# A change to a kernel

A Trainium2 kernel in Tile. Each change is traced through the code before it is run; then its result is given, and at the end why.

## The inputs

From the reference program:

~~~python
D_MODEL = 1024
BATCH = 1
SEQ = 256
DEPTH = 4
CHUNK = 64
N_MIXERS = 3
N_A = (DEPTH + 2) // 3
N_B = (DEPTH + 1) // 3
N_C = DEPTH // 3
D_FF = 2816
EPS = 1e-6
NEG_INF = -1e30
HEADS_A = 16
HEAD_DIM_A = D_MODEL // HEADS_A
LEFT_CHUNKS = 8
BAND = (LEFT_CHUNKS + 1) * CHUNK
REL_CLIP = 128
GMLP_CHUNK = 128
D_GATE = D_MODEL
GMLP_GROUPS = 8
GMLP_GROUP_DIM = D_GATE // GMLP_GROUPS
HEADS_C = 8
HEAD_DIM_C = D_MODEL // (2 * HEADS_C)
Q_BLOCK = 128
kernel_name = 'hybrid_streaming_interleaved_block'
_drawn_inputs = setup_inputs
def setup_inputs(seed: int = 0) -> dict:
    key = jax.random.key(seed)
    ks = jax.random.split(key, 20)
    def nrm(k, shape, scale):
        return jax.random.normal(k, shape, jnp.float32) * scale
    D = D_MODEL
    return {
        'x': nrm(ks[0], (BATCH, SEQ, D), 1.0),
        'norm_g': 1.0 + nrm(ks[1], (DEPTH, 6, D), 0.05),
        'ff1_w_in': nrm(ks[2], (DEPTH, D, 2 * D_FF), D ** -0.5),
        'ff1_w_out': nrm(ks[3], (DEPTH, D_FF, D), D_FF ** -0.5),
        'ff2_w_in': nrm(ks[4], (DEPTH, D, 2 * D_FF), D ** -0.5),
        'ff2_w_out': nrm(ks[5], (DEPTH, D_FF, D), D_FF ** -0.5),
        'a_w_qkv': nrm(ks[6], (N_A, D, 3 * D), D ** -0.5),
        'a_rel_bias': nrm(ks[7], (N_A, HEADS_A, 2 * REL_CLIP + 1), 0.5),
        'a_w_o': nrm(ks[8], (N_A, D, D), D ** -0.5),
        'b_w_in': nrm(ks[9], (N_B, D, 2 * D_GATE), D ** -0.5),
        'b_ln_g': 1.0 + nrm(ks[10], (N_B, D_GATE), 0.05),
        'b_ln_b': nrm(ks[11], (N_B, D_GATE), 0.05),
        'b_w_s': nrm(ks[12], (N_B, GMLP_GROUPS, GMLP_CHUNK, GMLP_CHUNK), GMLP_CHUNK ** -0.5),
        'b_b_s': 1.0 + nrm(ks[13], (N_B, GMLP_GROUPS, GMLP_CHUNK), 0.1),
        'b_w_o': nrm(ks[14], (N_B, D_GATE, D), D_GATE ** -0.5),
        'c_w_qkv': nrm(ks[15], (N_C, D, 3 * D), D ** -0.5),
        'c_lambda': nrm(ks[16], (N_C, 4, HEAD_DIM_C), 0.1),
        'c_subln_g': 1.0 + nrm(ks[17], (N_C, 2 * HEAD_DIM_C), 0.05),
        'c_w_o': nrm(ks[18], (N_C, D, D), D ** -0.5),
    }
def setup_inputs(seed=0):
    import zlib
    import numpy as np
    out = dict(_drawn_inputs(seed))
    spreads = {}
    factors = {'b_ln_g': 3.789, 'b_ln_b': 3.65}
    for name, (base, spread) in spreads.items():
        noise = np.random.default_rng([zlib.crc32(name.encode()), seed]).standard_normal(out[name].shape)
        drawn = base * np.exp(spread * noise) if base else spread * noise
        out[name] = jnp.asarray(drawn.astype(out[name].dtype))
    for name, factor in factors.items():
        out[name] = (out[name] * factor).astype(out[name].dtype)
    return out
~~~

## The kernel

This version passes the check below. Parts that the changes do not touch are left out, as marked.

~~~python
import math
from contextlib import ExitStack
import concourse.bass as bass
import concourse.tile as tile
from concourse import mybir
from concourse._compat import with_exitstack
from concourse.masks import make_identity
F32 = mybir.dt.float32
BF16 = mybir.dt.bfloat16
F32R = mybir.dt.float32r
AF = mybir.ActivationFunctionType
ALU = mybir.AluOpType
AX = mybir.AxisListType
P = 128
D = 1024
S = 256
DEPTH = 4
KD = D // P
DFF = 2816
NJ = DFF // P
# ... lines 21 to 27 left out
PIECE = 1024
SLOTS = 8
MASKED = -1e30
FAR = 1e32
WARM = 19
PUMP = 2
def _order(ks):
    steps = [(k, low) for k in ks for low in (False, True)]
    for i in range(1, len(steps) - 1, 2):
        steps[i], steps[i + 1] = steps[i + 1], steps[i]
    return steps
# ... lines 39 to 44 stand in the diff
def encoder_trunk_kernel(
    ctx: ExitStack,
    tc: tile.TileContext,
    x_t: bass.AP,
    gains: bass.AP,
    w: bass.AP,
    a_bias: bass.AP,
    b_ln_g: bass.AP,
    b_ln_b: bass.AP,
    b_ws: bass.AP,
    b_bs: bass.AP,
# ... lines 56 to 58 left out
):
    nc = tc.nc
    const = ctx.enter_context(tc.tile_pool(name="const", bufs=1))
    wpool = ctx.enter_context(tc.tile_pool(name="wpool", bufs=3))
    act = ctx.enter_context(tc.tile_pool(name="act", bufs=1))
    tmp = ctx.enter_context(tc.tile_pool(name="tmp", bufs=2))
    small = ctx.enter_context(tc.tile_pool(name="small", bufs=2))
    pp = ctx.enter_context(tc.tile_pool(name="pp", bufs=3, space=bass.MemoryType.PSUM))
    pst = ctx.enter_context(tc.tile_pool(name="pst", bufs=2, space=bass.MemoryType.PSUM))
# ... lines 68 to 70 left out
    class Stream:
        def __init__(self):
            self.pieces = {}
            self.raws = []
            self.now = 0
            self.split_next = 0
            self.allowed = SLOTS
            self.held = True
            self.pending = None
        def load(self):
            c = len(self.raws)
            raw = wpool.tile([P, WC], F32, tag="raw", name="w_raw")
            self.raws.append(raw)
            if c > 1:
                nc.sync.dma_start(raw, w[c])
        def split(self):
            i = self.split_next
            self.split_next += 1
            while len(self.raws) <= i // 2:
                self.load()
            raw = self.raws[i // 2][:, (i % 2) * PIECE:(i % 2 + 1) * PIECE]
            hi = wpool.tile([P, PIECE], F32R, tag="hi", name="w_hi", bufs=SLOTS)
            lo = wpool.tile([P, PIECE], F32R, tag="lo", name="w_lo", bufs=SLOTS)
            if i == 0:
                for a in range(0, PIECE, PIECE // 2):
                    self.high(raw, hi, slice(a, a + PIECE // 2))
                    self.low(raw, hi, lo, slice(a, a + PIECE // 2))
# ... lines 98 to 104 left out
        def high(self, raw, hi, cols):
            nc.scalar.copy(hi[:, cols], raw[:, cols])
        def low(self, raw, hi, lo, cols):
            nc.vector.tensor_tensor(lo[:, cols], raw[:, cols], hi[:, cols].bitcast(F32), op=ALU.subtract)
        def settle(self):
            if self.pending:
                self.low(*self.pending)
                self.pending = None
        def pump(self, most=None):
            while not self.held and self.split_next < min(self.allowed, 2 * w.shape[0]) and most != 0:
                self.split()
                most = most and most - 1
        def peek(self, ahead=0):
            if self.now + ahead == self.split_next - 1:
                self.settle()
            return self.pieces[self.now + ahead]
        def done(self, n=1, most=None):
            for _ in range(n):
                del self.pieces[self.now]
                self.now += 1
                self.allowed += 1
            self.pump(most)
        def hold(self):
            self.settle()
            self.held = True
        def resume(self, most):
            self.held = False
            self.pump(most)
    W = Stream()
# ... lines 134 to 140 left out
    turn = [False]
    def product2(o, wh, wl, x, ks, at, start, stop):
        turn[0] = not turn[0]
        for low in (False, True) if turn[0] else (True, False):
            for i, k in enumerate(ks):
                nc.tensor.matmul(
                    o[:, 0:S] if low else o, (wl if low else wh)[:, at + i, :], x(k)[:, 0, :] if low else x(k),
                    start=(start and i == 0 and low != turn[0]), stop=(stop and k == ks[-1] and low == turn[0]),
                    skip_group_check=True,
                )
    def pair():
        return pp.tile([P, 2, 512], F32, tag="pp", name="pp_t")
    def bank():
        return pst.tile([P, 512], F32, tag="pst", name="pst_t")
    xr = act.tile([P, KD, S], F32, tag="xr", name="xr")
    g_sb = const.tile([P, DEPTH, 6, KD], F32, name="g_sb")
    nc.scalar.dma_start(g_sb, gains)
    W.load()
    def load_x(a, b):
        nc.sync.dma_start(xr[:, a:b, :], x_t[:, a:b, :])
    def load_w(c, a, b):
        nc.sync.dma_start(W.raws[c][:, a:b], w[c][:, a:b])
# ... lines 163 to 168 left out
    W.load()
# ... lines 170 to 176 left out
    ones = const.tile([P, 2], F32, name="ones")
    nc.vector.memset(ones, 1.0)
    eps_t = const.tile([P, 1], F32, name="eps_t")
    nc.vector.memset(eps_t, EPS)
    eps2_t = const.tile([P, 1], F32, name="eps2_t")
    nc.vector.memset(eps2_t, EPS * EPS)
    for i in (1, 5):
        nc.vector.tensor_scalar_mul(g_sb[:, :, i, :], g_sb[:, :, i, :], 0.5)
    class Warm:
        def __init__(self):
            self.ps = pair()
# ... lines 188 to 191 left out
    def column_sums(ps, sq, first, last):
        for h in range(2):
            nc.tensor.matmul(
                ps[:, h:h + 1], sq[:, h * P:(h + 1) * P], ones[:, 0:1],
                start=(first and h == 0), stop=(last and h == 1), skip_group_check=True,
            )
    def inv_sqrt(src, bias, n, scale):
        sd = small.tile([P, n], F32, tag=f"sd{n}", name="sd")
        nc.scalar.activation(sd, src, AF.Sqrt, bias=bias, scale=scale)
        r = small.tile([P, n], F32, tag=f"rs{n}", name="rs")
        nc.vector.reciprocal(r, sd)
        return r
    def spread(col, ps):
        nc.tensor.matmul(ps, col.broadcast_to([P, P]), ident, start=True, stop=True)
    def spread2(r):
        ps = bank()
# ... lines 208 to 213 stand in the diff
            self.h, self.l = self.x[:, :, 0, :], self.x[:, :, 1, :]
            acc = tmp.tile([P, 2, S], F32, tag="sqacc", name="sqacc", bufs=1)
            self.acc, self.squares = acc, 0
# ... lines 217 to 222 stand in the diff
                    update.multiply(a, b)
                    update.add(a, b)
                    self.high(gain, a, b)
                    if b - a > 1:
                        for x in behind:
                            self.low(gain, *x)
                        behind = []
                    behind.append((a, b))
                    if a == 0:
                        self.square(6)
                self.low(gain, a, b)
                W.resume(1)
                W.settle()
                for a in (4, 0, 2):
                    self.square(a)
# ... lines 238 to 243 stand in the diff
        def begin(self, gain):
            for k in range(KD):
                self.high(gain, k, k + 1)
                self.low(gain, k, k + 1)
                if k == 0:
                    W.split()
            for i in range(3):
                W.split()
                W.settle()
# ... lines 253 to 261 stand in the diff
            self.squares += 1
            if self.squares == 1:
                return
            if self.squares > 2:
# ... lines 266 to 275 stand in the diff
            ps = bank()
            column_sums(ps, self.acc[:, 0, :], True, True)
            self.tok = inv_sqrt(ps[:, 0:2], eps_t, 2, 1.0 / D)
            nc.scalar.preload_act_table(func)
        def sums_spread(self, func):
            ps = bank()[:, 0:S]
            nc.tensor.matmul(ps, ones[:, 0:1].broadcast_to([P, P]), self.acc[:, 0, :], start=True, stop=True)
            self.bc = tmp.tile([P, S], F32, tag="rbc", name="rbc", bufs=1)
            nc.scalar.activation(self.bc, ps, AF.Sqrt, bias=eps_t, scale=1.0 / D)
            nc.scalar.preload_act_table(func)
            nc.vector.reciprocal(self.bc, self.bc)
        def spread(self):
            ps = spread2(self.tok)
            self.bc = tmp.tile([P, S], F32, tag="rbc", name="rbc", bufs=1)
            nc.scalar.copy(self.bc, ps)
    class Branch:
        def __init__(self, gain, n=None, ahead=None):
            self.gain, self.n, self.ahead, self.yg = gain, n, ahead, None
        def joined(self, d, o):
            if d == 0:
                self.yg = act.tile([P, KD, S], F32, tag="yg", name="yg")
            share = tmp.tile([P, 2, S], F32, tag="upd", name="share")[:, 0, :]
            nc.scalar.copy(share, o[:, S:2 * S])
            nc.vector.tensor_tensor(self.yg[:, d, :], o[:, 0:S], share, op=ALU.add)
            self.tile_done(d, self.yg[:, d, :])
        def tile_done(self, d, ps):
            if d == 0:
                self.acc = tmp.tile([P, S], F32, tag="ysq", name="ysq", bufs=1)
                if not self.yg:
                    self.yg = act.tile([P, KD, S], F32, tag="yg", name="yg")
            sq = tmp.tile([P, S], F32, tag="sq1", name="sq1") if d > 0 else self.acc
            nc.scalar.activation(sq, ps, AF.Square)
            nc.scalar.activation(self.yg[:, d, :], ps, AF.Copy, scale=self.gain[:, d:d + 1])
            if d == KD - 1:
                self.ss = bank()
                column_sums(self.ss, self.acc, True, False)
                self.fill = self.ahead or Warm()
                if self.ahead:
                    self.ahead.begin()
                self.fill(2)
                column_sums(self.ss, sq, False, True)
            elif d > 0:
                nc.vector.tensor_tensor(self.acc, self.acc, sq, op=ALU.add)
            elif self.n:
# ... lines 320 to 325 stand in the diff
            fb = spread2(f)
# ... lines 327 to 335 stand in the diff
            nc.vector.scalar_tensor_tensor(
                dst[:, 1, :], src, scale, dst[:, 0, :].bitcast(F32), op0=ALU.mult, op1=ALU.subtract
            )
        def x_parts(self, i):
            if 0 <= i < len(self.ks):
                d = self.ks[i]
                if i % 2 == 0:
                    tag = {"tag": "qk"} if i < 4 else {"tag": "sqacc", "bufs": 1}
                    self.xs = tmp.tile([P, 2 if i < 4 else 1, 2, S], F32R, name="ahead", **tag)
                self.x[d] = self.xs[:, i % 2]
                self.parts(self.x[d], xr[:, d, :], self.gain[:, d:d + 1])
        def tile_done(self, d, yg):
            for k in YLATE.get(d, ()) if self.late else (d,):
                if k in self.ks:
                    tag = {"tag": "hf", "bufs": 3} if self.ks.index(k) < 3 else {"tag": "gs"}
                    self.y[k] = tmp.tile([P, 2, S], F32R, name="ahead", **tag)
                    self.parts(self.y[k], yg[:, k, :], self.gain[:, k:k + 1])
        def begin(self):
# ... lines 354 to 363 stand in the diff
                        self.todo.append((o, w_, x, first, last and o is self.share))
# ... lines 365 to 397 stand in the diff
        n = math.prod(shape)
        return t[:, 0:n].rearrange("p (a b) -> p a b", a=shape[0]) if len(shape) > 1 else t[:, 0:n]
    def pairs(tag, n):
        return act.tile([P, LARGE[tag]], F32R, tag=tag, name=tag)[:, 0:2 * n * S].rearrange("p (k m s) -> p k m s", k=n, m=2)
    def blocks(piece):
        return [part.rearrange("p (k c) -> p k c", k=KD) for part in piece]
    def project_pair(n, together, between=lambda piece: None, finish=lambda ps: None, most=2, warm=None):
        if together:
            ps = n.ahead.ps
            ws = [blocks(W.peek(i)) for i in range(4)]
            for k, low in JOIN:
                for i in range(4):
                    if i == 0 and k in n.ahead.ks:
                        continue
                    o = ps[:, i // 2, i % 2 * S:(i % 2 + 1) * S]
                    for part in ws[i][:1] if low else ws[i]:
                        nc.tensor.matmul(
                            o, part[:, k, :], n.x[:, k, int(low), :],
                            start=((k, low) == JOIN[0] and i == 2 and part is ws[i][0]), stop=((k, low) == JOIN[-1]),
                            skip_group_check=True,
                        )
            n.ahead.join()
            W.done(4, 2)
        else:
            ps = pair()
            for i in range(4):
                wh, wl = blocks(W.peek())
                o = ps[:, i // 2, i % 2 * S:(i % 2 + 1) * S]
                passes = ((wh, 0), (wh, 1), (wl, 0))
                if i == 0:
                    order = [(k, m) for k in range(KD) for m in range(3)]
                else:
                    order = [(k, m) for m in range(3) for k in range(KD)]
                for at, (k, m) in enumerate(order):
                    part, low = passes[m]
                    nc.tensor.matmul(o, part[:, k, :], n.x[:, k, low, :], start=(at == 0), stop=(at == 3 * KD - 1))
# ... lines 434 to 438 left out
                W.done(1, most)
        return ps
    def project_apart(n, between, finish, most=2):
        for i in range(4):
            if i % 2 == 0:
                ps = pair()
            wh, wl = blocks(W.peek())
            product2(ps[:, i % 2, :], wh, wl, lambda k: n.x[:, k], range(KD), 0, True, True)
# ... lines 447 to 449 left out
            W.done(1, most)
    def ffn(l, which, update, ahead):
        n = Normed(update, g_sb[:, l, 4 * which, :])
        hs = [(a, pairs(tag, n)) for tag, a, n in (("l1", 16, 6), ("l0", 12, 4), ("h1", 8, 4), ("h0", 0, 8))]
        def hidden(k, n=1):
            a, t = next((a, t) for a, t in hs if k >= a)
            return t[:, k - a:k - a + n]
        first = l == 0 and which == 0
        steps = []
        def step():
            if steps:
                steps.pop(0)()
        def gate(jp, gates, ups):
            gs = tmp.tile([P, 2, S], F32, tag="gs", name="gs")
            nc.vector.tensor_tensor(gs, gates, n.bc.unsqueeze(1).broadcast_to([P, 2, S]), op=ALU.mult)
            nc.scalar.activation(gs, gs, AF.Silu)
            hf = tmp.tile([P, 2, S], F32, tag="hf", name="hf", bufs=3)
            h = hidden(2 * jp, 2)
            hh, hl = h[:, :, 0, :], h[:, :, 1, :]
            def high():
                nc.vector.tensor_tensor(hf, ups, gs, op=ALU.mult)
                nc.scalar.copy(hh, hf)
            steps.extend((high, lambda: nc.vector.tensor_tensor(hl, hf, hh.bitcast(F32), op=ALU.subtract)))
# ... lines 473 to 482 left out
        def finish(jp):
            def at(e, ps):
                if e == 0:
                    at.t = tmp.tile([P, 2, 2, S], F32, tag="qk", name="gu")
                share = tmp.tile([P, 2, S], F32, tag="upd", name="share")
                nc.scalar.copy(share, ps[:, :, S:2 * S])
                nc.vector.tensor_tensor(at.t[:, e], ps[:, :, 0:S], share, op=ALU.add)
                if e == 1:
                    while steps:
                        step()
                    gate(jp, at.t[:, :, 0, :], at.t[:, :, 1, :])
            return at
        for jp in range(NJ // 2):
            if jp == 0:
                held = project_pair(n, not first, **(dict(most=1, warm=Warm()) if first else {}))
# ... lines 498 to 506 stand in the diff
            while k < NJ:
                wh, wl = blocks(W.peek())
                ks = range(k, min(k + KD - b, NJ))
                k += len(ks)
                (product2 if apart else product)(
                    o if apart else o[:, 0:S], wh, wl, lambda i: hidden(i)[:, 0], ks, b, ks[0] == 0, k == NJ
                )
                b += len(ks)
                if b == KD:
                    if d == KD - 1 and k == NJ:
                        W.hold()
                    step()
                    W.done()
                    b = 0
            if apart:
                br.joined(d, o)
            else:
# ... lines 524 to 529 stand in the diff
        ws = [blocks(W.peek(e)) for e in range(4)]
        os = [ps[:, e, 0:S] for ps in (pair(), pair()) for e in range(2)]
        for k, low in ORDER:
            if not low:
                between(k)
            x = parts(k)
            for (wh, wl), o in zip(ws, os):
                for part in (wh,) if low else (wh, wl):
                    nc.tensor.matmul(
                        o, part[:, k, :], x[:, int(low), :], start=(k == 0 and part is wh and not low),
                        stop=(k == KD - 1 and low), skip_group_check=True,
                    )
            if low and k >= PUMP:
                W.pump(1)
        W.settle()
        for d in range(4):
            br.tile_done(d, os[d])
        W.done(4, 1)
        for d in range(4, KD):
            o = pair()[:, 0, 0:S]
            wh, wl = blocks(W.peek())
            product(o, wh, wl, parts, range(KD), 0, True, True)
            if d == KD - 1:
                W.hold()
                W.done()
            br.tile_done(d, o)
            if d < KD - 1:
                W.done(1, 1)
        return br.finish()
    def joined(early, outs):
        def parts(k, n=None):
            x = (early if k < 4 else outs)[0]
            return x[:, k % 4] if n is None else [x[:, k % 4:k % 4 + n, m, :] for m in range(2)]
# ... lines 563 to 597 stand in the diff
        nc.vector.tensor_tensor(
            qk, ps.rearrange("p e (u t) -> p (e u) t", u=2), n.bc.unsqueeze(1).broadcast_to([P, 4, S]), op=ALU.mult
        )
        return qk
    def scores(q, k):
        sc = pair()
        for n, (qt, kt) in enumerate(BLOCKS):
            for m in range(2):
                rows = slice(m * 64, (m + 1) * 64)
                nc.tensor.matmul(
                    sc[:, m, n * P:(n + 1) * P], q[rows, qt * P:(qt + 1) * P], k[rows, kt * P:(kt + 1) * P],
# ... lines 609 to 611 left out
    def soft_exp(s, scale):
# ... lines 613 to 615 left out
        if scale != 1.0:
            nc.vector.tensor_scalar_mul(nm, nm, scale)
        sums = small.tile([P, 2, 2], F32, tag="sums", name="sums")
        e = tmp.tile([P, 2, 3 * P], F32, tag="hf", name="ex", bufs=3)
        for m in range(2):
            for qt, cols in ((0, slice(0, P)), (1, slice(P, 3 * P))):
                nc.scalar.activation(
                    e[:, m, cols], s[:, m, cols], AF.Exp, bias=nm[:, m, qt:qt + 1], scale=scale,
                    accum_out=sums[:, m, qt:qt + 1],
                )
        return e, sums
    def inverse(sums):
        r = small.tile([P, 2, 2], F32, tag="rsum", name="rsum")
        nc.vector.reciprocal(r, sums)
        return r
    def transpose_probs(p, dst):
        ps = bank()
        for blk, at in ((0, 0), (2, 1), (1, 2)):
# ... lines 634 to 641 stand in the diff
            if j == 0:
                n.sums(AF.Exp)
                v_done(0, ps_v)
            if j == 1:
                n.spread()
            if j == 2:
                prepare()
        def finish(t):
            probs[t] = pending.pop(t)()
        def quarter(i, j):
            if j == 0:
                sc.extend(scores(qk[i][:, 2 * e, :], qk[i][:, 2 * e + 1, :]) for e in range(2))
            if j in (1, 2) and i > 0:
                transposes(2 * i - 3 + j, probs.pop(2 * i - 3 + j))
            if j in (0, 1):
                pending[2 * i + j] = softmax(2 * i + j, sc.pop(0))
# ... lines 658 to 664 left out
        last = KD // 2 - 1
        for i in range(last):
            project_pair(n, False, lambda j: quarter(i, j), scaled(i + 1))
        def late(j):
            if j == 0:
                sc.extend(scores(qk[last][:, 2 * e, :], qk[last][:, 2 * e + 1, :]) for e in range(2))
            if j < 2:
                transposes(2 * last - 2 + j, probs.pop(2 * last - 2 + j))
            if j == 0:
                for t in (2 * last, 2 * last + 1):
                    pending[t] = softmax(t, sc.pop(0))
            mix(j)
            if j == 0:
                W.settle()
            if j == 1:
                finish(2 * last)
            if j == 3:
                finish(2 * last + 1)
        wide.done = lambda: v_done(1, wide.ps)
        wide.run(late, 0, soon)
        def rest(e):
            transposes(2 * last + e, probs.pop(2 * last + e))
        return rest
    def mixer_a(l, i, update):
        n = Normed(update, g_sb[:, l, 2, :])
        ahead = Ahead(g_sb[:, l, 4, :], late=True)
# ... lines 691 to 694 left out
        t = act.tile([P, 2, 3 * P], F32, tag="yg", name="pt")
# ... lines 696 to 705 left out
            s = tmp.tile([P, 2, 3 * P], F32, tag="gs", name="s")
# ... lines 707 to 725 left out
        def v_done(c, ps):
            for t in range(2):
                nc.scalar.activation(v[:, t, c * 512:(c + 1) * 512], ps[:, t, :], AF.Copy, scale=n.tok[:, t:t + 1])
        early, outs = [], []
        def apply(tp):
            ps = pair()
            for e in range(2):
                for m in range(2):
                    h = 2 * (tp + e) + m
                    rows, cols = slice(m * 64, (m + 1) * 64), slice(h * 64, (h + 1) * 64)
                    nc.tensor.matmul(ps[rows, e, 0:S], v[:, 0, cols], pt[h][:, 0:S], start=True, stop=False)
                    nc.tensor.matmul(ps[rows, e, P:S], v[:, 1, cols], pt[h][:, S:3 * P], start=False, stop=True)
            return ps[:, :, 0:S]
        parts = joined(early, outs)
        def split(tp, src):
            oh, ol = parts(tp, 2)
            nc.scalar.copy(oh, src)
            nc.vector.tensor_tensor(ol, src, oh.bitcast(F32), op=ALU.subtract)
        def mix(j):
            if j == 0:
                early.append(pairs("l0", 4))
            if j in (0, 2):
                split(j, apply(j))
        def between(k):
            ahead.x_parts(k)
            if k == 0:
                outs.append(act.tile([P, KD, 2, S], F32R, tag="xp", name="op")[:, 0:4])
            if k == 1:
                late(0)
            if k == 2:
                late(1)
# ... lines 757 to 761 left out
        late = attention(n, softmax, transposes, v_done, mix)
        return project_out(parts, l, between, ahead)
    def mixer_b(l, i, update):
        n = Normed(update, g_sb[:, l, 2, :])
        ahead = Ahead(g_sb[:, l, 4, :], late=True)
        v = large("l0", (2, D))
        mb = large("l1", (4, D))
        lng, lnb = mb[:, 0, :], mb[:, 1, :]
        bs, ws = [mb[:, a, :].rearrange("p (g t) -> p g t", g=KD) for a in (2, 3)]
        nc.scalar.dma_start(ws, b_ws[i])
        nc.scalar.dma_start(lng, b_ln_g[i].unsqueeze(0).broadcast_to([P, D]))
        nc.scalar.dma_start(lnb, b_ln_b[i].unsqueeze(0).broadcast_to([P, D]))
        nc.scalar.dma_start(mb[:, 2, :], b_bs[i].unsqueeze(0).broadcast_to([P, D]))
        nc.gpsimd.affine_select(
            ws, ws, pattern=[[0, KD], [1, P]], compare_op=ALU.is_ge, fill=0.0, base=0, channel_multiplier=-1
        )
        st = small.tile([P, 2, 2, 6], F32, tag="bnst", name="bnst", bufs=1)
        mv = small.tile([P, 2, 2], F32, tag="mv", name="mv", bufs=1)
        def v_done(c, ps):
# ... lines 781 to 788 stand in the diff
        def between(q):
            if q == 0:
                n.sums(AF.Gelu)
                W.settle()
            if q == 1:
                v_done(0, ps_v)
            if q == 2:
                n.spread()
        wide.done = lambda: v_done(1, wide.ps)
        wide.run(between, 1)
        for t in range(2):
            nc.vector.bn_aggr(mv[:, t, :], st[:, t, :, :])
        r = inv_sqrt(mv[:, :, 1], eps_t, 2, 1.0)
        nc.scalar.preload_act_table(AF.Gelu)
        us = act.tile([P, KD, S], F32, tag="yg", name="us")
# ... lines 804 to 806 left out
        def split(jp):
            js = slice(2 * jp, 2 * jp + 2)
            nc.vector.tensor_tensor(y[:, js, :], y[:, js, :], us[:, js, :], op=ALU.mult)
            nc.scalar.copy(oh[:, js, :], y[:, js, :])
            nc.vector.tensor_tensor(ol[:, js, :], y[:, js, :], oh[:, js, :].bitcast(F32), op=ALU.subtract)
        def normalise(t):
            for scalar, op0, tensor, op1 in (
                (mv[:, t, 0:1], ALU.subtract, lng, ALU.mult), (r[:, t:t + 1], ALU.mult, lnb, ALU.add)
            ):
                nc.vector.scalar_tensor_tensor(v[:, t, :], v[:, t, :], scalar, tensor, op0=op0, op1=op1)
        def mix(jp):
            ps = pair()
            for e in range(2):
                g = 2 * jp + e
                for t in range(2):
                    nc.tensor.matmul(
                        ps[:, e, t * P:(t + 1) * P], v[:, t, g * P:(g + 1) * P], ws[:, g, :], start=True, stop=True
                    )
            for e in range(2):
                g = 2 * jp + e
                nc.vector.tensor_tensor(
                    y[:, g, :].rearrange("p (n t) -> p n t", n=2), ps[:, e, 0:S].rearrange("p (n t) -> p n t", n=2),
                    bs[:, g:g + 1, :].broadcast_to([P, 2, P]), op=ALU.add,
                )
        W.settle()
        for t in range(2):
            normalise(t)
        for jp in range(KD // 2):
            ps = pair()
            for e in range(2):
                wh, wl = blocks(W.peek())
                product(ps[:, e, 0:S], wh, wl, lambda k: n.x[:, k], range(KD), 0, True, True)
                if e == 1:
                    u = us[:, 2 * jp:2 * jp + 2, :]
                    nc.vector.tensor_tensor(u, ps[:, :, 0:S], n.bc.unsqueeze(1).broadcast_to([P, 2, S]), op=ALU.mult)
# ... lines 842 to 858 left out
    def mixer_c(l, i, update):
        n = Normed(update, g_sb[:, l, 2, :])
        ahead = Ahead(g_sb[:, l, 4, :], late=True)
# ... lines 862 to 892 left out
            s = tmp.tile([P, 2, 3 * P], F32, tag="gs", name="s")
# ... lines 894 to 916 left out
        def apply(g):
            ps = pair()[:, :, 0:2 * P]
            for t in range(2):
                for e in range(2):
                    cols = slice((2 * g + e) * P, (2 * g + e + 1) * P)
# ... lines 922 to 925 left out
            sq = tmp.tile([P, 2, 2 * P], F32, tag="upd", name="sqo")
# ... lines 927 to 930 left out
        def summed(g):
            cols = slice(4 * g, 4 * g + 4)
            nc.vector.reduce_sum(ss[:, cols], squares[g][0].rearrange("p t (e c) -> p (t e) c", e=2), axis=AX.X)
            eps = eps_s.rearrange("p g t e -> p (g t e)")
            nc.vector.tensor_tensor(ss[:, cols], ss[:, cols], eps[:, cols], op=ALU.add)
        def normed(g):
            r = inv_sqrt(ss[:, 4 * g:4 * g + 4], 0.0, 4, 1.0 / P)
            r = r.rearrange("p (t e) -> p t e", t=2).unsqueeze(3).broadcast_to([P, 2, 2, P])
            src, og = [x.rearrange("p t (e c) -> p t e c", e=2) for x in (squares[g][1], o[:, g])]
            nc.vector.tensor_tensor(og, src, r, op=ALU.mult)
        squares = {}
        parts = joined(early, outs)
        def split(g):
            ps = bank()
# ... lines 945 to 949 left out
            nc.scalar.activation(oh, ps, AF.Copy, scale=sub_g)
            nc.vector.scalar_tensor_tensor(ol, ps, sub_g, oh.bitcast(F32), op0=ALU.mult, op1=ALU.subtract)
# ... lines 952 to 962 left out
        def between(k):
            ahead.x_parts(k)
            if k == 0:
                outs.append(act.tile([P, KD, 2, S], F32R, tag="xp", name="op")[:, 0:4])
            if k == 1:
                late(0)
                apply(2)
                split(1)
            if k == 2:
                late(1)
                summed(2)
                normed(2)
            if k == 3:
                apply(3)
                summed(3)
                split(2)
                normed(3)
            if k == 5:
                split(3)
        ss = small.tile([P, 16], F32, tag="sso", name="sso", bufs=1)
        late = attention(n, softmax, transposes, v_done, mix, prepare, lambda: split(0))
        return project_out(parts, l, between, ahead)
# ... lines 985 to 991 stand in the diff
    for a in range(0, KD, 2):
        if a + 2 < KD:
            update.multiply(a + 2, a + 4)
        update.add(a, a + 2)
        nc.sync.dma_start(out[:, a:a + 2, :], xr[:, a:a + 2, :])
def _lay_out(i):
    import numpy as np
    def rows(a):
        return np.ascontiguousarray(a)
    def narrow(w):
        return w.reshape(KD, P, KD // 2, 2, P).transpose(2, 1, 3, 0, 4).reshape(-1, P, WC)
    def wide(w):
# ... lines 1004 to 1006 left out
    def deep(w):
        return w.reshape(NJ, P, KD, P).transpose(2, 0, 1, 3).reshape(-1, 16, P, P).transpose(0, 2, 1, 3).reshape(-1, P, WC)
    def attn(w):
        v = wide(w[:, 2 * D:])
        return [v[:2], two(w[:, :2 * D], KD), v[2:]]
    parts = []
    for l in range(DEPTH):
        j = l // 3
        parts += [two(i["ff1_w_in"][l], NJ), deep(i["ff1_w_out"][l])]
        if l % 3 == 0:
            parts += attn(i["a_w_qkv"][j]) + [narrow(i["a_w_o"][j])]
        elif l % 3 == 1:
            parts += [wide(i["b_w_in"][j][:, D:]), narrow(i["b_w_in"][j][:, :D]), narrow(i["b_w_o"][j])]
        else:
            parts += attn(i["c_w_qkv"][j]) + [narrow(i["c_w_o"][j])]
        parts += [two(i["ff2_w_in"][l], NJ), deep(i["ff2_w_out"][l])]
# ... lines 1023 to 1025 left out
    return {
# ... lines 1027 to 1033 left out
        "b_bs": rows(i["b_b_s"].reshape(-1, D)),
# ... lines 1035 to 1037 left out
def kernel(**inputs):
# ... lines 1039 to 1044 left out
    for name, a in laid.items():
        arrays[f"in_{name}"] = a
        args.append(nc.dram_tensor(f"in_{name}", a.shape, mybir.dt.from_np(a.dtype), kind="ExternalInput").ap())
    args.append(nc.dram_tensor("out_y", (P, KD, S), F32, kind="ExternalOutput").ap())
# ... lines 1049 to 1053 left out
~~~

## The check

Each version is built for the chip and then run in the instruction-level simulator with its race detector on. The run must end, and the outputs must be finite and agree with the reference within bounds. A version can fail by a data race, a semaphore race, a deadlock, NaN or inf, wrong values, a read of memory that it has not written, or a refusal by the build. The simulator fills memory that was never written with NaN and refuses most reads of bytes that still belong to an earlier tile. Tile gives a tile its slot at its first write; tiles of one tag take their slots in the order in which the code first writes them, while other ready work may be reordered; a deadlock over slots is found when the kernel is built.

## Change 1, to the kernel above

~~~diff
--- before.py
+++ after.py
@@ -39,6 +39,7 @@
 ORDER = _order(range(KD))
 PARTS = ((6, 7), (7, 8), (4, 6), (0, 2), (2, 4))
 YLATE = {4: (0, 1), 5: (2, 3)}
+HALF_PARTS = ((0, 1), (1, 2), (2, 4), (4, 6), (6, 8))
 JOIN = _order([k for a, b in PARTS for k in range(a, b)])
 DUMMY = [2, 1, 1] + [1, 0, 0] * 3 + [0] * 12
 @with_exitstack
@@ -208,6 +209,8 @@
         for h in range(2):
             spread(r[:, h:h + 1], ps[:, h * P:(h + 1) * P])
         return ps[:, 0:S]
+    def tokens(t):
+        return slice(0, S) if t is None else slice(t * P, (t + 1) * P)
     class Normed:
         def __init__(self, update, gain):
             self.x = act.tile([P, KD, 2, S], F32R, tag="xp", name="xp")
@@ -217,6 +220,8 @@
             self.ahead = update and update.ahead
             if update is None:
                 self.begin(gain)
+            elif update.halved:
+                self.halves(update, gain)
             else:
                 behind = []
                 for a, b in PARTS:
@@ -238,6 +243,33 @@
                 self.total()
                 self.ahead.scale(update)
             W.resume(0)
+        def halves(self, up, gain):
+            self.wide = Wide(self)
+            br = up.br
+            for a, b in HALF_PARTS:
+                if a == 6:
+                    br.half_sum(1)
+                up.multiply(a, b, 0)
+                up.add(a, b, 0)
+                self.high(gain, a, b, 0)
+            br.half_square(1, lambda: self.low(gain, 0, 4, 0))
+            self.wide.half(0, 0, 17)
+            br.half_factor(1, lambda: self.low(gain, 4, 6, 0))
+            self.low(gain, 6, KD, 0)
+            self.wide.half(0, 17, 20)
+            br.half_spread(1)
+            self.wide.half(0, 20, 24)
+            for a, b in HALF_PARTS:
+                up.multiply(a, b, 1)
+                up.add(a, b, 1)
+                self.high(gain, a, b, 1)
+            self.low(gain, 0, KD, 1)
+            W.resume(1)
+            W.settle()
+            for a in (0, 2, 4, 6):
+                self.square(a)
+            self.total()
+            W.pump(1)
         def total(self):
             nc.vector.tensor_tensor(self.acc, self.acc, self.sq, op=ALU.add)
             nc.vector.tensor_tensor(self.acc[:, 0, :], self.acc[:, 0, :], self.acc[:, 1, :], op=ALU.add)
@@ -253,9 +285,10 @@
                 for a in ((0, 2, 4), (6,), ())[i]:
                     self.square(a)
             self.total()
-        def high(self, gain, a, b):
+        def high(self, gain, a, b, t=None):
+            cols = tokens(t)
             for k in range(a, b):
-                nc.scalar.activation(self.h[:, k, :], xr[:, k, :], AF.Copy, scale=gain[:, k:k + 1])
+                nc.scalar.activation(self.h[:, k, cols], xr[:, k, cols], AF.Copy, scale=gain[:, k:k + 1])
         def square(self, a):
             if not self.squares:
                 nc.scalar.activation(self.acc, xr[:, a:a + 2, :], AF.Square)
@@ -266,10 +299,11 @@
                 nc.vector.tensor_tensor(self.acc, self.acc, self.sq, op=ALU.add)
             self.sq = tmp.tile([P, 2, S], F32, tag="sq2", name="sq2")
             nc.scalar.activation(self.sq, xr[:, a:a + 2, :], AF.Square)
-        def low(self, gain, a, b):
+        def low(self, gain, a, b, t=None):
+            cols = tokens(t)
             for k in range(a, b):
                 nc.vector.scalar_tensor_tensor(
-                    self.l[:, k, :], xr[:, k, :], gain[:, k:k + 1], self.h[:, k, :].bitcast(F32),
+                    self.l[:, k, cols], xr[:, k, cols], gain[:, k:k + 1], self.h[:, k, cols].bitcast(F32),
                     op0=ALU.mult, op1=ALU.subtract,
                 )
         def sums(self, func):
@@ -320,6 +354,48 @@
                 nc.vector.scalar_tensor_tensor(self.acc, self.n.acc[:, 0, :], EPS, sq, op0=ALU.mult, op1=ALU.add)
             if self.ahead:
                 self.ahead.tile_done(d, self.yg)
+        def last_halves(self, blocks):
+            self.o = pair()
+            self.fs, self.fbs = {}, {}
+            for t in range(2):
+                todo = []
+                cols = tokens(t)
+                for run in blocks:
+                    turn[0] = not turn[0]
+                    for low in (False, True) if turn[0] else (True, False):
+                        todo += [(low, wl if low else wh, x) for wh, wl, x in run]
+                for i, (low, w_, x) in enumerate(todo):
+                    nc.tensor.matmul(
+                        self.o[:, t, 0:P] if low else self.o[:, t, 0:2 * P], w_, x[:, 0, cols] if low else x[:, :, cols],
+                        start=(i == 0), stop=(i == len(todo) - 1), skip_group_check=True,
+                    )
+                    if t == 1 and i == 19:
+                        self.half_factor(0)
+                    if t == 1 and i == 29:
+                        self.half_spread(0)
+                if t == 0:
+                    self.half_sum(0)
+                    self.half_square(0)
+            return Update(self.yg, None, None, None, self)
+        def half_sum(self, t):
+            share = tmp.tile([P, 2, S], F32, tag="upd", name="share")[:, 0, 0:P]
+            nc.scalar.copy(share, self.o[:, t, P:2 * P])
+            nc.vector.tensor_tensor(self.yg[:, KD - 1, tokens(t)], self.o[:, t, 0:P], share, op=ALU.add)
+        def half_square(self, t, then=lambda: None):
+            y, acc = self.yg[:, KD - 1, tokens(t)], self.acc[:, tokens(t)]
+            sq = tmp.tile([P, S], F32, tag="sq1", name="sq1")[:, 0:P]
+            nc.scalar.activation(sq, y, AF.Square)
+            nc.scalar.activation(y, y, AF.Copy, scale=self.gain[:, KD - 1:KD])
+            then()
+            nc.vector.tensor_tensor(acc, acc, sq, op=ALU.add)
+        def half_factor(self, t, then=lambda: None):
+            ss = bank()[:, 0:1]
+            nc.tensor.matmul(ss, self.acc[:, tokens(t)], ones[:, 0:1], start=True, stop=True)
+            then()
+            self.fs[t] = inv_sqrt(ss, eps2_t if self.n else eps_t, 1, 1.0 / D)
+        def half_spread(self, t):
+            self.fbs[t] = bank()[:, 0:P]
+            spread(self.fs[t], self.fbs[t])
         def finish(self):
             f = inv_sqrt(self.ss[:, 0:2], eps2_t if self.n else eps_t, 2, 1.0 / D)
             self.fill(6)
@@ -327,9 +403,9 @@
             self.fill(36 if self.ahead else 12)
             return Update(self.yg, f, fb, self.ahead)
     class Ahead:
-        def __init__(self, gain, wide=False, late=False):
-            self.gain, self.wide, self.late = gain, wide, late
-            self.ks = (2, 3) if wide else (0, 1, 2, 3)
+        def __init__(self, gain, late=False):
+            self.gain, self.late = gain, late
+            self.ks = (0, 1, 2, 3)
             self.x, self.y, self.todo = {}, {}, []
         def parts(self, dst, src, scale):
             nc.scalar.activation(dst[:, 0, :], src, AF.Copy, scale=scale)
@@ -354,10 +430,7 @@
             self.ps, self.share = pair(), bank()
             for o, xs in ((self.ps[:, 0, :], self.x), (self.share, self.y)):
                 for k in self.ks:
-                    if self.wide:
-                        wh, wl = [part.rearrange("p (k c) -> p k c", k=2)[:, k % 2, :] for part in W.peek(k // 2)]
-                    else:
-                        wh, wl = [part[:, k, :] for part in blocks(W.peek())]
+                    wh, wl = [part[:, k, :] for part in blocks(W.peek())]
                     for m, (w_, h) in enumerate(((wh, 0), (wl, 0), (wh, 1))):
                         x = xs[k][:, h, :]
                         first, last = (k, m) == (self.ks[0], 0), (k, m) == (self.ks[-1], 2)
@@ -365,33 +438,31 @@
         def __call__(self, n):
             while self.todo and n > 0:
                 o, w_, x, first, last = self.todo.pop(0)
-                if self.wide:
-                    nc.tensor.matmul(o, x[:, 0:P], w_, start=first, stop=last, skip_group_check=True)
-                else:
-                    nc.tensor.matmul(o[:, 0:S], w_, x, start=first, stop=last, skip_group_check=True)
-                n -= 2 if self.wide else 1
+                nc.tensor.matmul(o[:, 0:S], w_, x, start=first, stop=last, skip_group_check=True)
+                n -= 1
         def scale(self, update):
-            if self.wide:
-                self.fy = tmp.tile([P, 512], F32, tag="hf", bufs=3, name="fy")
-                nc.scalar.activation(self.fy, self.share, AF.Copy, scale=update.f[:, 0:1])
-            else:
-                self.fy = tmp.tile([P, S], F32, tag="gs", name="fy")
-                nc.scalar.copy(self.fy, self.share[:, 0:S])
-                nc.vector.tensor_tensor(self.fy, self.fy, update.fb, op=ALU.mult)
+            self.fy = tmp.tile([P, S], F32, tag="gs", name="fy")
+            nc.scalar.copy(self.fy, self.share[:, 0:S])
+            nc.vector.tensor_tensor(self.fy, self.fy, update.fb, op=ALU.mult)
         def join(self):
-            o = self.ps[:, 0, :] if self.wide else self.ps[:, 0, 0:S]
+            o = self.ps[:, 0, 0:S]
             nc.vector.tensor_tensor(o, o, self.fy, op=ALU.add)
     class Update:
-        def __init__(self, yg, f, fb, ahead):
+        def __init__(self, yg, f, fb, ahead, halved=None):
             self.yg, self.f, self.fb, self.ahead, self.t = yg, f, fb, ahead, {}
-        def multiply(self, a, b):
-            t = tmp.tile([P, 2, S], F32, tag="upd", name="upd")[:, 0:b - a, :]
+            self.br = self.halved = halved
+        def multiply(self, a, b, half=None):
+            fb = self.fb if half is None else self.br.fbs[half]
+            n = S if half is None else P
+            t = tmp.tile([P, 2, S], F32, tag="upd", name="upd")
+            t = t.rearrange("p a (b s) -> p (a b) s", s=n)[:, 0:b - a, :]
             nc.vector.tensor_tensor(
-                t, self.yg[:, a:b, :], self.fb.unsqueeze(1).broadcast_to([P, b - a, S]), op=ALU.mult
+                t, self.yg[:, a:b, tokens(half)], fb.unsqueeze(1).broadcast_to([P, b - a, n]), op=ALU.mult
             )
             self.t[a] = t
-        def add(self, a, b):
-            nc.vector.tensor_tensor(xr[:, a:b, :], xr[:, a:b, :], self.t.pop(a), op=ALU.add)
+        def add(self, a, b, half=None):
+            x = xr[:, a:b, tokens(half)]
+            nc.vector.tensor_tensor(x, x, self.t.pop(a), op=ALU.add)
     LARGE = {"h0": 4 * D, "h1": 2 * D, "l0": 2 * D, "l1": 4 * D}
     def large(tag, shape, dtype=F32):
         t = act.tile([P, LARGE[tag]], dtype, tag=tag, name=tag)
@@ -498,9 +569,10 @@
             else:
                 project_apart(n, between(jp), finish(jp))
         nc.scalar.preload_act_table(AF.Sqrt)
+        halved = which == 0
         br = Branch(g_sb[:, l, 4 * which + 1, :], n, ahead)
         b = 0
-        for d in range(KD):
+        for d in range(KD - 1 if halved else KD):
             apart = d < KD - 1
             o = pair()[:, 0, :]
             k = 0
@@ -524,6 +596,17 @@
                 br.tile_done(d, o[:, 0:S])
             if ahead:
                 ahead.x_parts(d)
+        if halved:
+            runs, k, i = [], 0, 0
+            while k < NJ:
+                wh, wl = blocks(W.peek(i))
+                n_ = min(KD - b, NJ - k)
+                runs.append([(wh[:, b + m, :], wl[:, b + m, :], hidden(k + m)[:, 0]) for m in range(n_)])
+                k, b, i = k + n_, 0, i + 1
+            up = br.last_halves(runs)
+            W.hold()
+            W.done(i)
+            return up
         return br.finish()
     def project_out(parts, l, between, ahead):
         br = Branch(g_sb[:, l, 3, :], None, ahead)
@@ -563,35 +646,42 @@
         return parts
     class Wide:
         def __init__(self, n):
-            self.n, self.q, self.ahead = n, 0, n.ahead
+            self.n, self.q = n, 0
+            self.ps = pair()
+            self.todo = [(k, 0, m) for k in range(KD) for m in range(2)] + [(k, 1, 0) for k in range(KD)]
+        def half(self, t, a, b):
+            for i in range(a, b):
+                k, low, m = self.todo[i]
+                nc.tensor.matmul(
+                    self.ps[:, t, :], self.n.x[:, k, low, tokens(t)],
+                    W.peek(k // 2)[m].rearrange("p (k c) -> p k c", k=2)[:, k % 2, :],
+                    start=(i == 0), stop=(i == len(self.todo) - 1), skip_group_check=True,
+                )
+        def first(self):
+            self.half(1, 0, len(self.todo))
+            W.done(4, 3)
         def block(self, piece, kk, low):
             wh, wl = [part.rearrange("p (k c) -> p k c", k=2)[:, kk % 2, :] for part in piece]
             for xs, ws in ((self.n.l, wh),) if low else ((self.n.h, wh), (self.n.h, wl)):
                 for t in range(2):
-                    if t == 0 and self.ahead and kk in self.ahead.ks:
-                        continue
                     nc.tensor.matmul(
                         self.ps[:, t, :], xs[:, kk, t * P:(t + 1) * P], ws,
-                        start=((kk, low) == self.order[0] and ws is wh and not (t == 0 and self.ahead)),
+                        start=((kk, low) == self.order[0] and ws is wh),
                         stop=((kk, low) == self.order[-1]), skip_group_check=True,
                     )
         def run(self, between=lambda q: None, most=2, soon=lambda: None):
-            self.ps = self.ahead.ps if self.ahead else pair()
-            self.order = JOIN if self.ahead else ORDER
+            self.ps = pair()
+            self.order = ORDER
             for kk, low in self.order:
                 self.block(W.peek((kk // 2) - self.q), kk, low)
                 if kk == KD - 1 and not low:
                     soon()
-                if low and kk % 2 and not self.ahead:
+                if low and kk % 2:
                     if kk == KD - 1:
                         self.done()
                     between(kk // 2)
                     W.done(1, most)
                     self.q = (kk + 1) // 2 % 4
-            if self.ahead:
-                self.ahead.join()
-                W.done(4, most)
-            self.ahead = None
     BLOCKS = ((0, 0), (1, 1), (1, 0))
     def scale_qk(n, ps):
         qk = tmp.tile([P, 4, S], F32, tag="qk", name="qk")
@@ -634,8 +724,8 @@
             nc.tensor.transpose(ps[:, at * P:(at + 1) * P], p[:, blk * P:(blk + 1) * P], ident)
         nc.scalar.copy(dst, ps[:, 0:3 * P])
     def attention(n, softmax, transposes, v_done, mix, prepare=lambda: None, soon=lambda: None):
-        wide = Wide(n)
-        wide.run()
+        wide = n.wide
+        wide.first()
         ps_v = wide.ps
         qk, sc, pending, probs = {}, [], {}, {}
         def early(j):
@@ -781,8 +871,8 @@
             for t in range(2):
                 nc.scalar.activation(v[:, t, c * 512:(c + 1) * 512], ps[:, t, :], AF.Gelu, scale=n.tok[:, t:t + 1])
                 nc.vector.bn_stats(st[:, t, c, :], v[:, t, c * 512:(c + 1) * 512])
-        wide = Wide(n)
-        wide.run()
+        wide = n.wide
+        wide.first()
         for k in range(KD):
             ahead.x_parts(k)
         ps_v = wide.ps
@@ -985,7 +1075,7 @@
     mixers = (mixer_a, mixer_b, mixer_c)
     update = None
     for l in range(DEPTH):
-        update = ffn(l, 0, update, Ahead(g_sb[:, l, 2, :], True))
+        update = ffn(l, 0, update, None)
         update = mixers[l % 3](l, l // 3, update)
         update = ffn(l, 1, update, Ahead(g_sb[:, l + 1, 0, :]) if l + 1 < DEPTH else None)
     update.multiply(0, 2)
~~~

### Trace

1. Hunks in order.
 - `HALF_PARTS` is added, and `tokens(t)` gives 0:256, 0:128 or 128:256.
 - `Normed` gains a `halves` route, which touches xr, xp, PSUM pairs (`pp`) and banks (`pst`), and the weight stream `W`.
 - `high` and `low` take a token half.
 - `Branch` gains `last_halves`, `half_sum`, `half_square`, `half_factor` and `half_spread`. They use tags upd, sq1, pst, pp and the new small tags sd1 and rs1.
 - `Ahead` loses its wide form.
 - `Update` gains `halved`, and `multiply`/`add` take a half.
 - `ffn` with `which == 0` ends its loop at d = 6 and gives d = 7 to `last_halves`.
 - `Wide` allocates its pair in `__init__` and gains `half` and `first`. `run` loses the ahead case.
 - `attention` and `mixer_b` use `n.wide.first()`.
 - The driver passes `None` as ahead to the first ffn.

2. Piece arithmetic for the last tile. Tiles d = 0..6 use 7*22 = 154 blocks. 154 mod 8 = 2, so b = 2 on entry. The `n_ = min(KD - b, NJ - k)` trips are:
 - k=0, b=2: 6 blocks at wh[2..7]
 - k=6, b=0: 8 blocks
 - k=14, b=0: 8 blocks
 The sum is 22, and i = 3. All 176 blocks are 22 whole pieces, so `W.done(3)` lands on the mixer's first piece.

3. Are the peeked pieces split? The last `W.done()` in d = 6 pumps without limit, so split_next = now+8 and peek(0..2) exist. Then `W.hold()` settles, and `done(3)` pumps nothing because held is true. With the new now, split_next = now+5. `Wide.half` peeks k//2 = 0..3, so it is covered.

4. Could a later split overwrite a piece still needed? `W.resume(1)` splits now+5, whose slot held now-3, an ffn piece whose readers were all emitted before. `W.pump(1)` splits now+6, on the slot of now-2. `first()` reads 0..3 and only then `W.done(4, 3)` splits now+7..now+9. The slots of now-1, now and now+1 have all their readers earlier in the code, so no slot cycle forms. Six pieces remain ahead. `project_pair` needs one, and mixer_b's `run` peeks 0 or 1 ahead.

5. Accumulation in `last_halves`. Each block gives two matmuls, 44 per half. With turn True the first is wh into columns 0:256 with start. With turn False the first is wl into 0:128 with start. Does 128:256 then accumulate stale data? The Trainium skill's PSUM page says a first matmul clears the bits of its whole 2 KiB bank, so the first wh matmul overwrites 128:256 and adds on 0:128. Halves t = 0 and t = 1 lie in separate banks of the pair, so t = 1's start leaves half 0 alone. Stop falls on item 43. Moving operand `x[:, :, cols]` is [128,2,128], 256 columns for 256 outputs, F32R on both sides. Triggers i == 19 and 29 both occur.

6. Is o read while the PE writes? `half_sum(0)` reads bank 0 while t = 1 writes bank 1. `half_sum(1)` comes after item 43, and Tile orders it on bank 1. The addition takes one PSUM tensor and one SBUF tensor, so the one-PSUM-input rule holds.

7. Norm statistic. `tile_done` for d = 0..6 fills acc, the EPS term entering at d = 0. `half_square` adds tile 7 for each half, squaring before the gain multiply, in the order of `tile_done`. `half_factor(0)` reads acc[:, 0:128] after that add. The product with ones is [128,1], `inv_sqrt(..., 1, ...)` keeps [128,1], and `spread` makes out[m,n] = r[n] over 128 columns. That is what `multiply` broadcasts. eps2_t is chosen since `self.n` is set.

8. `halves`, token half 0. `multiply` views [128,2,256] as [128,4,128]; the stride of a is 256 = 2*128, so it merges. Trips (0,1), (1,2), (2,4), (4,6), (6,8) cover all k, and t has at most 2 rows. At a = 6 `half_sum(1)` writes yg[:,7,128:256], while `multiply(6, 8, 0)` reads 0:128, which `half_square(0)` finished. Then `low(0..4)` precedes `half(0, 0, 17)`. Items 0..15 are highs k = 0..7, and item 16 is (0,1,0), low k = 0, written. Items 17..19 are lows 1..3, written. Items 20..23 are lows 4..7, written by `low(gain, 4, 6, 0)` inside `half_factor` and `low(gain, 6, KD, 0)`. Every read follows its write.

9. Half 1. `half_square(1)` precedes `half_factor(1)`, and `half_spread(1)` precedes `multiply(..., 1)`. `low(gain, 0, KD, 1)` precedes `first()`, whose 24 items use ps bank 1 with their own start. Products are hh, h*lo and l*hi, the three of the removed `block` route. The removed ahead skipped some k; `half` does all eight, so no join is owed.

10. Slots of `pst` (two). The factor bank of half 0 is freed after its Sqrt. fbs[0] is held through the five multiplies, factor 1 takes the other, and spread 1 comes after the last read of fbs[0]. No third live bank is asked for. `pp`, with three slots, holds br.o until `half_sum(1)`, then wide.ps beside it. upd tiles are consumed in order with at most two live. sqacc is first written by `square(0)`, and its old reader was the ffn's d = 0. ysq has no new writer before `half_factor(1)`.

11. Squares: 0, 2, 4, 6 after all of xr is updated. `self.squares` runs 1..4, the last sq is added by `total()`. `W.resume(0)` pumps nothing.

12. Names and leftovers. `Wide.done` is set before each `run`, and `first` does not call it. `ps_v = wide.ps` is taken before `run` replaces it. `n.ahead` is None only for the mixers' Normed, and `project_pair(together)` sees updates from `finish()` with an ahead. `W.peek(...)[m]` needs the stored pair to be indexable; its assignment is left out. The two ffn `steps` drain at k = 8 and k = 16 of d = 0, so dropping step() at d = 7 loses nothing.

13. Space. Visible: wpool 90112 + act 81920 + tmp 37888 = 209920 bytes of about 208 KiB. Printed const tiles and small tags, ident included, bring about 2.1 KB more. The change adds sd1 and rs1, two slots each of 32 bytes, 128 bytes in all, and less than 0.9 KB seems to remain. Left-out tiles keep this from being exact.

14. Weighing. No step ended in a fault. The riskiest access is `half(0, 0, 17)`, reading half-written xp and pieces 0..3 while held; it is closed by `self.low(gain, 0, 4, 0)` and the five pieces remaining after `W.done(i)`. The remaining doubt is 128 bytes of space and unseen lines. The forecast is a pass.

Verdict before the run: it passes the check (chance of passing: 86 in 100).

### Result

The version passed the check.

## Why change 1 passed

A near version read memory that it had not written, or went out of bounds:

~~~text
RuntimeError: Attempt to read data for sbuf tensor xp_1902 (id: 272) accessed memory that's potentially conflicting with
  - xp_127 (line 216, id: 15)
~~~

From that version to this one:

~~~diff
--- before.py
+++ after.py
@@ -40,5 +40,5 @@
 PARTS = ((6, 7), (7, 8), (4, 6), (0, 2), (2, 4))
 YLATE = {4: (0, 1), 5: (2, 3)}
-HALF_PARTS = ((0, 1), (1, 4), (4, 8))
+HALF_PARTS = ((0, 1), (1, 2), (2, 4), (4, 6), (6, 8))
 JOIN = _order([k for a, b in PARTS for k in range(a, b)])
 DUMMY = [2, 1, 1] + [1, 0, 0] * 3 + [0] * 12
@@ -248,21 +248,16 @@
             br = up.br
             for a, b in HALF_PARTS:
+                if a == 6:
+                    br.half_sum(1)
                 up.multiply(a, b, 0)
                 up.add(a, b, 0)
-                if a < 4:
-                    self.high(gain, a, b, 0)
-            br.half_sum(1)
-            self.high(gain, 4, 5, 0)
-            self.low(gain, 0, 2, 0)
-            br.half_square(1)
-            self.high(gain, 5, 6, 0)
-            self.low(gain, 2, 4, 0)
-            self.wide.half(0, 0, 15)
-            br.half_factor(1)
-            self.high(gain, 6, KD, 0)
-            self.low(gain, 4, KD, 0)
-            self.wide.half(0, 15, 19)
+                self.high(gain, a, b, 0)
+            br.half_square(1, lambda: self.low(gain, 0, 4, 0))
+            self.wide.half(0, 0, 17)
+            br.half_factor(1, lambda: self.low(gain, 4, 6, 0))
+            self.low(gain, 6, KD, 0)
+            self.wide.half(0, 17, 20)
             br.half_spread(1)
-            self.wide.half(0, 19, 24)
+            self.wide.half(0, 20, 24)
             for a, b in HALF_PARTS:
                 up.multiply(a, b, 1)
@@ -387,13 +382,15 @@
             nc.scalar.copy(share, self.o[:, t, P:2 * P])
             nc.vector.tensor_tensor(self.yg[:, KD - 1, tokens(t)], self.o[:, t, 0:P], share, op=ALU.add)
-        def half_square(self, t):
+        def half_square(self, t, then=lambda: None):
             y, acc = self.yg[:, KD - 1, tokens(t)], self.acc[:, tokens(t)]
             sq = tmp.tile([P, S], F32, tag="sq1", name="sq1")[:, 0:P]
             nc.scalar.activation(sq, y, AF.Square)
             nc.scalar.activation(y, y, AF.Copy, scale=self.gain[:, KD - 1:KD])
+            then()
             nc.vector.tensor_tensor(acc, acc, sq, op=ALU.add)
-        def half_factor(self, t):
+        def half_factor(self, t, then=lambda: None):
             ss = bank()[:, 0:1]
             nc.tensor.matmul(ss, self.acc[:, tokens(t)], ones[:, 0:1], start=True, stop=True)
+            then()
             self.fs[t] = inv_sqrt(ss, eps2_t if self.n else eps_t, 1, 1.0 / D)
         def half_spread(self, t):
~~~

The easiest place to break is the first run of matmuls on half-written `xp`. In `Wide.todo`, items 0 to 15 are the high parts, two for each k, and items 16 to 23 are the low parts. `self.wide.half(0, 0, 17)` therefore reads `h` for all eight k and `l` for k = 0. The loop over `HALF_PARTS` now runs `self.high(gain, a, b, 0)` on every trip, so k = 0 to 7 are written first. `br.half_square(1, lambda: self.low(gain, 0, 4, 0))` writes the low part.

The near version guarded the loop's call with `if a < 4:`, added highs 4 and 5, and then issued `self.wide.half(0, 0, 15)`. Items 12 to 14 are k = 6 twice and k = 7 once, but `self.high(gain, 6, KD, 0)` came only later in the code. `xp` has one slot (`bufs=1`), so those bytes still belonged to an older tile. This fits the refusal of a read of `xp_1902` against `xp_127`. The message does not name the matmul; item 12 is the likely one.

The deciding rule comes from the check's text and the message: most reads of bytes that still belong to an earlier tile are refused, this one included. Tile does not move a later write ahead of a read.

On a chip. No chip run of this version is shown, and a pass in the simulator leaves that open.

The trace in hindsight. The forecast was right. Step 8 decided it: it counted items 0..15 as highs and found every read of 17, 20 and 24 items preceded by its write. Step 12 is false in "`n.ahead` is None only for the mixers' Normed": the first ffn has `update` None, so `self.ahead = update and update.ahead` is None there too; `project_pair(n, not first, ...)` keeps it off the joined route. Step 9 is also false in calling the `block` route removed: `Wide.block` stays, with its ahead case cut, and `run` still calls it; only the first pass now goes through `half`. The three products it lists are right. The recounts of steps 2, 3, 4, 5 and 13 hold. Step 12's indexable peek and step 13's 2.1 KB of small tiles rested partly on left-out lines; the pass settles that the build fits and the peek works.

To carry over. When a change starts matmuls on a tile before all of it is written, expand the work list by index and match each index range against the writes that stand before it in the code.
